# A change to a kernel

A Trainium2 kernel in raw Bass. Each change is traced through the code before it is run; then its result is given, and at the end why.

## The inputs

From the reference program:

~~~python
D_MODEL = 1024
BATCH = 1
SEQ = 512
DEPTH = 1
DEC_BATCH = 8
DEC_SEQ = 8
PAST_LEN = 1024
PAGE_SIZE = 128
SSM_WIDTH = D_MODEL // 2
SSM_GROUP = 16
SSM_GROUPS = SSM_WIDTH // SSM_GROUP
SSM_STATE = 64
N_HEADS = 8
N_KV_HEADS = 2
Q_PER_KV = N_HEADS // N_KV_HEADS
HEAD_DIM = 64
ATTN_WIDTH = N_HEADS * HEAD_DIM
KV_WIDTH = N_KV_HEADS * HEAD_DIM
WINDOW = 128
ROPE_DIM = HEAD_DIM // 4
ROPE_THETA = 500000.0
SPLITS = [SSM_WIDTH, SSM_WIDTH + ATTN_WIDTH, SSM_WIDTH + ATTN_WIDTH + KV_WIDTH,
          SSM_WIDTH + ATTN_WIDTH + 2 * KV_WIDTH, SSM_WIDTH + ATTN_WIDTH + 2 * KV_WIDTH + D_MODEL]
IN_WIDTH = SSM_WIDTH + ATTN_WIDTH + 2 * KV_WIDTH + 2 * D_MODEL
PEER_HEADS = 8
PEER_KEYS = 128
PEER_EXPERTS = PEER_KEYS * PEER_KEYS
PEER_KEY_DIM = 128
PEER_HALF = PEER_KEY_DIM // 2
PEER_TOPK = 16
PEER_BLOCK = 128
ALPHA = (2.0 * DEPTH) ** 0.25
BETA = (8.0 * DEPTH) ** -0.25
LN_EPS = 1e-5
NEG_INF = -1e30
kernel_name = "hybrid_s5_swa_peer_deepnorm_step"
~~~

The reference program's inputs, by name, type and shape:

~~~text
x_prompt: float32 [1, 512, 1024]
x_sample: float32 [8, 8, 1024]
cache_k_win: float32 [1, 8, 128, 2, 64]
cache_v_win: float32 [1, 8, 128, 2, 64]
state_ssm_re: float32 [1, 8, 32, 64]
state_ssm_im: float32 [1, 8, 32, 64]
w_in: float32 [1, 1024, 3328]
b_in: float32 [1, 3328]
ssm_a_re: float32 [1, 32, 64]
ssm_a_im: float32 [1, 32, 64]
ssm_log_dt: float32 [1, 32]
ssm_b_re: float32 [1, 32, 64, 16]
ssm_b_im: float32 [1, 32, 64, 16]
ssm_c_re: float32 [1, 32, 16, 64]
ssm_c_im: float32 [1, 32, 16, 64]
ssm_d: float32 [1, 512]
w_glu: float32 [1, 512, 2048]
b_glu: float32 [1, 2048]
attn_sinks: float32 [1, 8]
w_attn_up: float32 [1, 512, 1024]
w_out: float32 [1, 1024, 1024]
ln1_g: float32 [1, 1024]
ln1_b: float32 [1, 1024]
peer_wq: float32 [1, 1024, 1024]
peer_k1: float32 [1, 8, 128, 64]
peer_k2: float32 [1, 8, 128, 64]
peer_u: float32 [1, 16384, 1024]
peer_v: float32 [1, 16384, 1024]
ln2_g: float32 [1, 1024]
ln2_b: float32 [1, 1024]
~~~

## The kernel

This version passes the check below. Parts that the changes do not touch are left out, as marked.

~~~python
import math
from contextlib import ExitStack
import numpy as np
import concourse.bass as bass
from concourse import mybir
F32, U32 = mybir.dt.float32, mybir.dt.uint32
ALU, ACT = mybir.AluOpType, mybir.ActivationFunctionType
AX = mybir.AxisListType.X
DM, SEQ, NSEQ, STEP, PAST = 1024, 512, 8, 8, 1024
SSM, G, GC, NS = 512, 32, 16, 64
NH, NKV, HD, WIN, ROPE = 8, 2, 64, 128, 16
HP = NH // NKV
NE, KEYS, TOPK, HALF = 16384, 128, 16, 64
# ... lines 14 to 18 left out
TILES = [(0, 64)] + [(64 + 128 * j, 128) for j in range(4)]
# ... lines 20 to 23 left out
ORDER = [1, 0, 2, 3, 4]
PIECES = 8
LATER_PIECES = 6
EARLY = 72
U_PLACES = ([0, 1, 2, 3, 4, 5, 10], [0, 1, 2, 3, 10, 11], [0, 1, 2, 3] + list(range(6, 12)))
V_PLACES = ([0, 1, 2, 3, 4, 5, 6, 7, 8], [0, 1, 2, 3, 4, 5], [0, 1, 2, 3, 4, 5] + list(range(9, 15)))
V_LAG = {1: 4, 0: 4, 2: 4, 3: 4, 4: 8}
LAST_BY_VECTOR = 8
SPREAD = 184
CHOSEN_FROM, CHOSEN_TO = 50, 112
COST = {"top": (5.0, 0), "choose": (4.6, 0), "index": (5.0, 0), "sc": (0, 2.5), "s": (4.1, 1.0), "p": (2.8, 0), "pt": (0, 1.4),
        "pv": (0.4, 1.6), "qkv": (2.4, 10.3), "turn": (0, 1.2), "gs": (0, 5.5), "ga": (0, 5.5), "merge": (2.2, 8.2), "wo": (0, 3.5), "wo_last": (0, 7.0), "drain_wo": (0.7, 0),
        "ln": (6.2, 0), "xt": (0, 1.3), "wq": (0.3, 5.5), "fold": (0, 0), "wait": (4.0, 0), "final": (7.0, 0)}
DOT, V_BY_VECTOR, V_BY_TENSOR = 1.31, 1.29, 1.95
SLOT, LANDING, IN_FLIGHT = 2.6, 4.0, 4
VECTOR_BEHIND = {"qkv": 2, "s": 1, "p": 1, "pv": 1, "merge": 2, "drain_wo": 1, "ln": 1}
# ... lines 40 to 46 stand in the diff
          ("cc", 2 * GP * GC), ("k12", NH * KEYS), ("maskp", 2 * WIN),
          ("h0", 2 * GP * NSEQ), ("dskip", G * GC), ("masks", 2 * (WIN + 64)), ("rope", 5 * ROPE), ("bgs", 8), ("bga", 8), ("bglu", 16),
          ("sinkp", NH), ("sinks", NKV), ("iota", TOPK), ("bqkv", 768)]
SM, _c = {}, 0
for _n, _w in _SMALL:
    SM[_n] = (_c, _c + _w)
    _c += _w
SMC = _c
def n_slots(t):
    return 64 if t == 0 else 128
def choices(t):
    return CHOICES.get(t, [(0, 4), (4, 8)])
def part_of(t, h):
    return next(p for p, (h0, h1) in enumerate(choices(t)) if h0 <= h < h1)
def chosen(t, p):
    return sum(len(choices(o)) for o in ORDER[:ORDER.index(t)]) + p + 1
def schedule():
    gates = lambda m: [("gs", 0, m), ("ga", 0, m)]
    s = [("tables",), ("u",), ("ut",), ("uc",), ("qkv", 0), ("ca", 0), ("qkv", 1), ("ca", 1), ("wt",),
         ("turn", 0), ("turn", 1), ("ws",), ("rec",), ("k", 0), ("k", 1),
         ("ss",)] + gates(0) + gates(1) + gates(2) + gates(3)
    s += [("pvs",), ("s", 0, 0), ("p", 0, 0)] + gates(4) + gates(5) + [("pt", 0, 0), ("pv", 0, 0), ("s", 0, 1), ("p", 0, 1)] + gates(6) + gates(7)
# ... lines 69 to 78 stand in the diff
    for n in range(1, len(parts)):
# ... lines 80 to 87 stand in the diff
            mix.append(first[n])
    for m in range(8):
        mix += [[("gs", 1, m)], [("ga", 1, m)], [("merge", 1, m)]]
    mix += [[("wo", k)] for k in range(8)]
    mix += [[("drain_wo", 2, 0), ("drain_wo", 2, 1), ("wo_last", 4, 0)], [("ln", 2)], [("wo_last", 4, 1)]]
    mix += [[("drain_wo", 3, 0), ("drain_wo", 3, 1)], [("ln", 3)], [("drain_wo", 4, 0), ("drain_wo", 4, 1), ("xt", 2)], [("ln", 4)], [("xt", 3)]]
    mix += [[("wait",)], [("xt", 4)], [("wait",)]] + [[("wq", 1, h)] for h in range(8)]
    mix += [[("sc", 2, 0), ("sc", 2, 1)], [("wait",)]] + [[("top", 2, h)] for h in range(2)] + [[("choose", 2, 0)], [("index", 2, 0)]]
    tops = [[("top", 0, h)] for h in range(4)] + [[("choose", 0, 0), ("sc", 0, 1)], [("index", 0, 0)]]
    tops += [[("top", 0, h)] for h in range(4, 8)] + [[("choose", 0, 1)], [("index", 0, 1), ("fold",)]]
    cost = lambda entry: sum(sum(COST[i[0]]) for i in entry)
    rate = sum(cost(e) for e in mix + tops) / SPREAD
    slots, placed = 0, 0.0
    for t in ORDER[:2]:
        for c in range(n_slots(t) // HALF_STEP):
            s.append(("peer", t, c))
            if c == 1 and t != ORDER[0]:
                s.append(("final", ORDER[0]))
            for k in range(HALF_STEP):
# ... lines 107 to 110 left out
                while mix and placed + sum(map(cost, entries)) + cost(mix[0]) / 2 <= rate * slots:
                    entries.append(mix.pop(0))
# ... lines 113 to 116 left out
    assert not mix and not tops
    late = [[("top", 2, 2)], [("top", 2, 3), ("sc", 2, 2)], [("choose", 2, 1)], [("index", 2, 1)]]
    late += [[("top", 2, h)] for h in range(4, 8)] + [[("choose", 2, 2)], [("index", 2, 2)]]
    for t in ORDER[2:]:
        s.append(("banks", t))
        nxt = [("sc", t + 1, 0), ("sc", t + 1, 1)] + [("top", t + 1, h) for h in range(4)] + [("choose", t + 1, 0), ("index", t + 1, 0)]
        nxt += [("top", t + 1, h) for h in range(4, 8)] + [("choose", t + 1, 1), ("index", t + 1, 1)]
        for c in range(n_slots(t) // HALF_STEP):
            s.append(("peer", t, c))
            if c == 1:
                s.append(("final", ORDER[ORDER.index(t) - 1]))
# ... lines 128 to 133 left out
    s.append(("final", ORDER[-1]))
    return s
def mixer_first(items):
    out, held = [], None
    for item in items:
# ... lines 139 to 146 left out
def half_steps_behind(items, lag):
    out, held, begun, between = [], [], False, False
    for item in items:
# ... lines 150 to 169 left out
def rows_on_vector(items):
    steps = [(t, c) for t in ORDER[:2] for c in range(n_slots(t) // HALF_STEP)]
    load = []
    for engine, order in enumerate((half_steps_behind(items, VECTOR_BEHIND), mixer_first(items))):
        sums, n = [0.0] * (len(steps) + 1), -1 + engine
        for item in order:
            if item[0] == "peer" and item[1] not in ORDER[:2]:
# ... lines 177 to 197 left out
    ns = n_slots(ORDER[-1])
    return out | {(ORDER[-1], k) for k in range(ns - LAST_BY_VECTOR + 1, ns, 2)}
def item_jobs(item):
# ... lines 201 to 236 left out
    if k == "wo":
        return [(("wo", t, hf), "D", [(1, "wo", i) for i in range(8)]) for t in (2, 3) for hf in range(2)] if a[0] == 0 else []
    if k == "wo_last":
        return [(("wo", *a), "D", [(a[0] > 1, "wo", i) for i in range(8)])]
    if k == "xt":
        return [(("xt", a[0], hf), "A", []) for hf in range(2)]
    if k == "wq":
        return [(("wq", *a), "A", [(a[0], "wq", a[1])])]
    if k in ("wqf", "wql"):
        return [((k, *a), "A", [(0, "wq", a[0])])]
    if k == "sc":
        return [(("sc", a[0], side, a[1]), "S", []) for side in range(2)]
    if k == "last":
        return [(("po", a[0], hf), "P", []) for hf in range(2)]
    return []
class Plan:
    def __init__(self):
        self.items = schedule()
# ... lines 255 to 261 stand in the diff
            kinds[item[0]] = kinds.get(item[0], 0) + 1
            self.index[item] = kinds[item[0]]
            for key, who, pieces in item_jobs(item):
                if key[0] == "po":
                    bank = 6 + key[2]
                elif key[0] == "sc":
                    bank = key[2] + (4 if key[3] == 0 or key[1] < 2 else 2)
                elif at < scores:
                    bank, turn = turn % 8, turn + 1
                else:
                    bank, turn = turn % 4, turn + 1
# ... lines 273 to 282 left out
            if item[0] == "top" and item[2] + 1 == choices(item[1])[part_of(*item[1:])][1]:
                scores_read += 2
            self.passed[item] = (n, counts["D"], counts["A"], scores_read)
def hybrid_step(nc, io):
    plan = Plan()
    pieces = plan.pieces
    slot_of, nth_of, before_in_slot, holds = {}, {}, {}, {}
    ahead, late = [(0, "wq", h) for h in range(AHEAD)], [(1, "wo", i) for i in (6, 7)]
    for i, p in enumerate(pieces):
        slot = PIECES + ahead.index(p) if p in ahead else PIECES + AHEAD + late.index(p) if p in late else \
# ... lines 293 to 297 left out
    with ctx:
        def sb(name, shape, dt=F32):
            return ctx.enter_context(nc.sbuf_tensor(name, shape, dt))
        def sem(name):
            return ctx.enter_context(nc.semaphore(name))
# ... lines 303 to 306 left out
        R = sb("region", [128, 31944])
# ... lines 308 to 310 left out
        stat = sb("stat", [128, 80])
# ... lines 312 to 322 left out
        def view(at, *dims):
            v = R[:, at:at + math.prod(dims)]
            if len(dims) == 2:
                v = v.rearrange("p (a b) -> p a b", a=dims[0])
            if len(dims) == 3:
                v = v.rearrange("p (a b c) -> p a b c", a=dims[0], b=dims[1])
            if len(dims) == 4:
                v = v.rearrange("p (a b c d) -> p a b c d", a=dims[0], b=dims[1], c=dims[2])
            return v
# ... lines 332 to 352 left out
        def P_of(j, kv):
            return Pg[(2 if kv else 1) if j else 0]
        PTg = [view(3328, 2, 4, 128), view(28800, 2, 4, 128)]
        kc, vc = view(23296, NSEQ, WIN), view(23296 + 1024, NSEQ, WIN)
        sg = view(11008, 2, 8, 192)
        gateg = [view(2304, 2, 1, 192), view(23936, 2, 3, 384)]
        partg = [view(2688, 2, 192), view(30848, 2, 384)]
        mTg = [view(23296, KT, 192), view(27776, KT, 384)]
        q2P0, q2B = view(23296, NH, WIN), view(23936, NH, 384)
        def q2T(t, h):
# ... lines 363 to 369 stand in the diff
        ln1, ln2 = view(11008, 2, DM), view(18176, 2, DM)
        x1 = [view(a, DM) for a in (0, 1024, 15104, 16128, 17152)]
        early_rows = [view(15104 + 1024 * i, DM) for i in range(5)]
        ring_u = [view(5888 + 1024 * i, DM) for i in range(4)] + early_rows[0:2] + [wring[:, i, :] for i in (0, 1, 2, 3, 6, 7)]
        ring_v = [view(a, DM) for a in (9984, 20224, 21248, 22272)] + [disc[:, 0:DM], small[:, SM["h0"][0]:SM["h0"][0] + DM]] + \
                 early_rows[2:5] + [wring[:, 4 + i, :] for i in range(2)] + [view(27008 + 1024 * i, DM) for i in range(4)]
        late_place = [view(23936 + 1024 * i, 1024) for i in range(2)]
        def weights(p):
            return wring[:, slot_of[p], :] if slot_of[p] < PIECES else late_place[slot_of[p] - PIECES - AHEAD] if p[0] else \
                ring_v[AHEAD_PLACES + slot_of[p] - PIECES]
        diag = small[:, SM["bb"][0]:SM["cc"][1]].rearrange("p (a b) -> p a b", a=DIAGS)
        cand = view(13056, TOPK, TOPK)
        eq = view(13056, NH * TOPK // 2, TOPK)
        acc = view(14080, DM)
        scr = view(2048, 256)
        v16, i16f = view(2304, 2, NH, TOPK), view(2560, 2, NH, TOPK)
        top = view(2816, NH, TOPK)
        posf, ef = view(2944, 2, NH * TOPK), view(3200, 2, NH * TOPK)
        gts, gtf = view(3456, 2, 128), view(3712, 64)
        hdot, hact, aact = view(3776, 2, 128), view(4032, 2, 128), view(4288, 2, 128)
        i16 = view(4544, 2, NH, TOPK).bitcast(U32)
        pos = view(4800, NH, TOPK).bitcast(U32)
        pos2 = view(4928, 2, NH * TOPK).bitcast(U32)
        idx, idxf = view(5184, 2, 128).bitcast(U32), view(5440, 64).bitcast(U32)
# ... lines 394 to 396 left out
        filled = sem("bank_filled")
        drained = {"D": sem("bank_drained_by_vector"), "A": sem("bank_drained_by_scalar"), "S": sem("scores_read_by_vector"),
                   "P": sem("row_sums_read_by_vector")}
        w_here = [sem(f"weights_in_slot{i}") for i in range(PIECES + AHEAD + 2)]
        small_in, xT_in, caches_in, x_in, ln_in = (sem(n) for n in ("small_in", "xT_in", "caches_in", "x_in", "ln_in"))
        tables_in = sem("ssm_parameters_in")
        xT2_in, x2_in, ln2_in = sem("xT2_in"), sem("x2_in"), sem("ln2_in")
        vstep, astep, pstep = sem("vector_step"), sem("scalar_step"), sem("gpsimd_step")
        tables_ready = sem("ssm_tables_ready")
        toep_zero = sem("toeplitz_zeroed")
        kernel_ready = sem("impulse_response_ready")
        toep_in = sem("toeplitz_placed")
        states_ready, later_states = sem("chunk_states_ready"), sem("later_chunk_states_ready")
        roped = sem("rotary_done")
        scored = sem("scores_masked")
        expd_s = sem("exponentials_ready")
        inverse_s = sem("inverse_sums_ready")
        probs = sem("probabilities_ready")
        sig = sem("gates_ready")
        merged = sem("merged_part_ready")
        var_s, std_s = sem("variance_ready"), sem("deviation_ready")
# ... lines 418 to 424 stand in the diff
        dots, v_used, v_used_d = sem("u_dot_done"), sem("v_rows_used"), sem("v_rows_used_by_vector")
        act_s, a_s, diag_s = sem("gelu_ready"), sem("activation_ready"), sem("diagonal_ready")
        y_s, y_out = sem("y_tile_ready"), sem("y_stored")
        kv_out, ssm_out, win_out = sem("kv_stored"), sem("ssm_stored"), sem("cached_window_stored")
        block = ctx.enter_context(nc.Block())
        def wait_item(eng, item):
            f, d, a, sc = plan.passed[item]
            eng.wait_ge(filled, f)
            eng.wait_ge(drained["D"], d)
            eng.wait_ge(drained["A"], a)
            if sc:
                eng.wait_ge(drained["S"], sc)
# ... lines 437 to 441 left out
        for t in ORDER:
# ... lines 443 to 447 left out
        class Ring:
            def __init__(self, places):
                self.place, self.nth, self.before, holds = [], [], [], {}
                for q in range(len(on_dve)):
                    part, first = (0, 0) if q < EARLY else (1, EARLY) if q < slot_base[2] else (2, slot_base[2])
                    p = places[part][(q - first) % len(places[part])]
# ... lines 454 to 461 left out
        def _(sp):
            xv = io["xT"].rearrange("(k p) n -> p k n", p=128)
            sp.dma_start(xT[:, :, 0:192], xv[:, :, 0:192]).then_inc(xT_in, 16)
            for i, p in enumerate(pieces):
# ... lines 466 to 473 left out
                if p == (1, "gs", 5):
                    wait_item(sp, ("sc", 0, 1))
# ... lines 476 to 479 left out
                    for t in GROUPS[1]:
                        t0, tn = TILES[t]
                        sp.dma_start(x1[t][0:tn, :], io["x"][t0:t0 + tn, :]).then_inc(x2_in, 16)
# ... lines 483 to 486 left out
        def _(pool):
# ... lines 488 to 517 left out
            nc.gpsimd.tensor_tensor(st1, H[:, :, :, 0:NSEQ], a8[:, 0].unsqueeze(3).broadcast_to([128, 2, GP, NSEQ]), ALU.mult).then_inc(pstep, 1)
            nc.gpsimd.tensor_tensor(st2, H[:, 1::-1, :, 0:NSEQ], a8[:, 1].unsqueeze(3).broadcast_to([128, 2, GP, NSEQ]),
# ... lines 520 to 526 left out
            for t in GROUPS[0]:
                t0, tn = TILES[t]
                pool.dma_start(x1[t][0:tn, :], io["x"][t0:t0 + tn, :]).then_inc(x_in, 16)
            wait_item(pool, ("merge", 0, 7))
            pool.dma_start(ln1, io["lnp"].rearrange("p (a b) -> p a b", a=4)[:, 0:2, :]).then_inc(ln_in, 16)
            wait_item(pool, ("ht",))
            def place(q):
                t = next(t for t in ORDER[::-1] if slot_base[t] <= q)
                return t, q - slot_base[t], idxf if t == 0 else idx[:, ORDER.index(t) % 2, :]
            def u_row(q):
# ... lines 537 to 541 left out
                for p, (h0, h1) in enumerate(choices(t)):
                    if t and k == TOPK * h0:
                        pool.wait_ge(idx_s, chosen(t, p))
# ... lines 545 to 552 left out
            def v_row(q):
# ... lines 554 to 556 left out
                elif v_at.place[q] in range(AHEAD_PLACES, AHEAD_PLACES + AHEAD):
                    pool.wait_ge(filled, plan.filled[("wql", AHEAD - 1)])
                pool.indirect_dma_start(ring_v[v_at.place[q]], None, io["pv"],
                                        bass.IndirectOffsetOnAxis(ind[:, k:k + 1], 0)).then_inc(g_v[v_at.place[q]], 16)
            for t in ORDER:
                first, end = slot_base[t], slot_base[t] + n_slots(t)
                for q in range(first, end):
                    u_row(q)
                    if q - V_LAG[t] >= first:
# ... lines 566 to 569 left out
        def _(pe):
# ... lines 571 to 763 left out
            def do_wo(k):
                if k == 0:
                    after(("up", 1, 7))
                w = arrived(1, "wo", k)
                for t in (2, 3):
                    for hf in range(2):
                        b = enter(("wo", t, hf)) if k == 0 else bank[plan.bank[("wo", t, hf)]]
                        last = mm(b[:, :], mTg[1][:, k, rel(t):rel(t) + 128], w[:, 512 * hf:512 * hf + 512], start=k == 0, stop=k == KT - 1)
                        if k == KT - 1:
                            last.then_inc(filled, 1)
            def do_wo_last(t, hf):
                g, tn = group(t), TILES[t][1]
                after(("up" if g else "gl", g, 7))
                b = enter(("wo", t, hf))
                for k in range(KT):
                    w = arrived(g, "wo", k)
                    last = mm(b[0:tn, :], mTg[g][:, k, rel(t):rel(t) + tn], w[:, 512 * hf:512 * hf + 512], start=k == 0, stop=k == KT - 1)
# ... lines 781 to 788 stand in the diff
                        last = tr(b[:, 128 * i:128 * i + tn], x1[t][0:tn, 128 * k:128 * k + 128], ident[0:tn, 0:tn])
                    last.then_inc(filled, 1)
            def do_wq(g, h):
                c0, cn = COLS[g]
                after(("xt", GROUPS[g][-1], 1))
                b = enter(("wq", g, h))
                w = arrived(g, "wq", h).rearrange("p (k n) -> p k n", k=8)
                for k in range(KT):
                    last = mm(b[:, 0:cn], w[:, k, :], xT[:, k, c0:c0 + cn], start=k == 0, stop=k == KT - 1)
                last.then_inc(filled, 1)
            def do_wqf(h):
                after(("xt", 1, 1))
                b = enter(("wqf", h))
                w = arrived(0, "wq", h).rearrange("p (k n) -> p k n", k=8)
                for k in range(KT):
                    last = mm(b[:, 0:128], w[:, k, :], xT[:, k, 64:192], start=k == 0, stop=k == KT - 1)
                last.then_inc(filled, 1)
            def do_wql(h):
                after(("xt", 0, 1))
                b = enter(("wql", h))
                w = arrived(0, "wq", h).rearrange("p (k n) -> p k n", k=8)
                for k in range(KT):
                    last = mm(b[:, 0:64], w[:, k, :], xT[:, k, 0:64], start=k == 0, stop=k == KT - 1)
                last.then_inc(filled, 1)
# ... lines 813 to 819 stand in the diff
                    rows = slice(64 * side, 64 * side + 64)
                    b = enter(("sc", t, side, i))
                    for h in range(h0, h1):
                        last = mm(b[0:tn, 128 * (h - h0):128 * (h - h0) + 128], q2T(t, h)[rows], k12[rows, h, :],
                                  start=True, stop=True)
                    last.then_inc(filled, 1)
            def weigh(t, slots):
                tn, ns, base = TILES[t][1], n_slots(t), slot_base[t]
                for k in slots:
                    q = base + k
# ... lines 830 to 850 left out
            here = {"u": do_u, "ut": do_ut, "uc": do_uc, "wt": do_wt, "k": do_k, "ws": do_ws, "y": do_y, "ht": do_ht, "qkv": do_qkv,
                    "turn": do_turn, "ss": do_ss, "pvs": do_pvs, "s": do_s, "pt": do_pt, "pv": do_pv, "gs": do_gs, "ga": do_ga, "ups": do_ups, "merge": do_merge,
                    "wo": do_wo, "wo_last": do_wo_last, "xt": do_xt, "wq": do_wq, "wqf": do_wqf, "wql": do_wql, "sc": do_sc, "peer": do_peer, "last": do_last}
            for item in mixer_first(plan.items):
# ... lines 855 to 857 left out
        def _(dve):
            V = nc.vector
            steps = [0]
            def step(ins):
                steps[0] += 1
                ins.then_inc(vstep, 1)
                dve.wait_ge(vstep, steps[0])
# ... lines 865 to 871 left out
            def cmul(out, x, y, t1, t2):
                n = x.shape[2]
                step(V.tensor_tensor(t1, x, y[:, 0:1, :].broadcast_to([128, 2, n]), ALU.mult))
                step(V.tensor_tensor(t2, x[:, 1::-1, :], y[:, 1:2, :].broadcast_to([128, 2, n]), ALU.mult))
# ... lines 876 to 880 left out
            def small_tables():
# ... lines 882 to 885 left out
                step(V.scalar_tensor_tensor(out=w, in0=a_, scalar=1.0 / 256, in1=cx[:, 7, 0:1, :].broadcast_to([128, 2, GP]),
# ... lines 887 to 902 left out
                step(V.tensor_tensor(wk, a_, tb[:, 1:2, :].broadcast_to([128, 2, GP]), ALU.mult))
# ... lines 904 to 907 left out
                def over_c(x):
                    return x.unsqueeze(2).broadcast_to([128, GP, GC])
# ... lines 910 to 921 left out
                step(V.tensor_copy(a8[:, 0], pw[:, 0:1, :, 8].broadcast_to([128, 2, GP])))
                step(V.tensor_scalar(a8[:, 1, 0, :], pw[:, 1, :, 8], -1.0, None, ALU.mult))
                step(V.tensor_copy(a8[:, 1, 1, :], pw[:, 1, :, 8]))
            def outer(out0, out1, x, powers, hf, n, sign):
                g = slice(8 * hf, 8 * hf + 8)
                t1, t2 = T1[:, :, 0:n, :], T2[:, :, 0:n, :]
                X = [x[:, r, g, :].unsqueeze(2).broadcast_to([128, 8, n, GC]) for r in range(2)]
                Q = [powers[r][:, g, :].unsqueeze(3).broadcast_to([128, 8, n, GC]) for r in range(2)]
# ... lines 930 to 937 left out
            def do_tables():
# ... lines 939 to 942 left out
                step(V.tensor_copy(H[:, :, :, 0:NSEQ], s("h0", 2, GP, NSEQ)))
# ... lines 944 to 948 left out
            def do_k(hf):
# ... lines 950 to 952 left out
                step(V.tensor_tensor(eye_d[0:GC], s("dskip", G, GC)[0:GC], ident[0:GC, 0:GC].unsqueeze(1).broadcast_to([GC, G, GC]), ALU.mult))
# ... lines 954 to 968 left out
            def do_qkv(t):
# ... lines 970 to 978 left out
                cos, sin = (rope[0:tn, t, r, :].unsqueeze(1).broadcast_to([tn, 10, 8]) for r in range(2))
# ... lines 980 to 986 left out
            def softmax_begin(scores, sink, width, st):
                mx, ex = (stat[:, 8 * i:8 * i + width] for i in range(2))
                step(V.tensor_reduce(mx, scores, AX, ALU.max))
# ... lines 990 to 992 left out
            def softmax_end(n, scores, width, st):
                ex, sm, rs = (stat[:, 8 * i:8 * i + width] for i in range(1, 4))
                dve.wait_ge(expd_s, n)
                step(V.tensor_reduce(sm, scores, AX, ALU.add))
                step(V.tensor_tensor(sm, sm, ex, ALU.add))
                V.reciprocal(rs, sm).then_inc(inverse_s, 1)
                dve.wait_ge(inverse_s, n)
            masks, maskp = s("masks", 2, WIN + 64), s("maskp")
            def do_ss():
# ... lines 1002 to 1006 left out
                sk = stat[:, 60:64]
                step(V.tensor_copy(sk.rearrange("p (a b) -> p a b", a=2), s("sinks").unsqueeze(2).broadcast_to([128, 2, 2])))
# ... lines 1009 to 1018 left out
            def do_s(j, kv):
                P = P_of(j, kv)
                for hf in range(2):
# ... lines 1022 to 1025 left out
                    if j == 0:
                        step(V.memset(o[:, :, 0:128], NEG))
                        drain(("s", j, kv, hf), V.scalar_tensor_tensor(
                            out=o[:, :, 128:256], in0=b[:, :].rearrange("p (a n) -> p a n", a=2)[:, :, 128:256], scalar=HD ** -0.5,
                            in1=maskp[:, 128:256].unsqueeze(1).broadcast_to([128, 2, 128]), op0=ALU.mult, op1=ALU.add))
                    else:
                        drain(("s", j, kv, hf), V.scalar_tensor_tensor(
                            out=o, in0=b[:, :].rearrange("p (a n) -> p a n", a=2), scalar=HD ** -0.5,
                            in1=maskp.unsqueeze(1).broadcast_to([128, 2, 256]), op0=ALU.mult, op1=ALU.add))
# ... lines 1035 to 1046 left out
            def do_merge(g, m):
# ... lines 1048 to 1051 left out
                gt, q = gateg[g][:, m % 2, :, :], partg[g]
                s_gate, a_gate = (gt[:, 0], gt[:, 1]) if g else (sg[:, 0, m], sg[:, 1, m])
                b = full(("gl", g, m))
                dve.wait_ge(drained["A"], plan.drained[("gb", g, m)][1])
                half = V.scalar_tensor_tensor(out=q[:, 0], in0=b[:, 0:cn], scalar=s("bglu")[:, m:m + 1], in1=gt[:, 2 if g else 0],
                                              op0=ALU.add, op1=ALU.mult)
                if g == 0:
                    step(half)
                    step(V.tensor_tensor(q[:, 0], q[:, 0], s_gate, ALU.mult))
                    drain(("gl", g, m), V.tensor_tensor(mTg[g][:, m, :], q[:, 0], a_gate, ALU.add))
                    return
                drain(("gl", g, m), half)
                step(V.tensor_tensor(q[:, 0], q[:, 0], s_gate, ALU.mult))
                b = full(("up", g, m))
# ... lines 1066 to 1076 stand in the diff
                step(V.reciprocal(stat[0:tn, 78:79], stat[0:tn, 79:80]))
                for hf in range(2) if halves else ():
                    a = slice(512 * hf, 512 * hf + 512)
                    step(V.scalar_tensor_tensor(out=r[:, a], in0=r[:, a], scalar=mv[:, 0:1], in1=ln[0:tn, 0, a], op0=ALU.subtract, op1=ALU.mult))
                    V.scalar_tensor_tensor(out=out[:, a], in0=r[:, a], scalar=stat[0:tn, 78:79], in1=ln[0:tn, 1, a],
                                           op0=ALU.mult, op1=ALU.add).then_inc(halves, 1)
                if halves:
                    return
                step(V.scalar_tensor_tensor(out=r, in0=r, scalar=mv[:, 0:1], in1=ln[0:tn, 0, :], op0=ALU.subtract, op1=ALU.mult))
                return V.scalar_tensor_tensor(out=out, in0=r, scalar=stat[0:tn, 78:79], in1=ln[0:tn, 1, :], op0=ALU.mult, op1=ALU.add)
            def wo_half(t, hf):
                tn, half = TILES[t][1], slice(512 * hf, 512 * hf + 512)
                b = full(("wo", t, hf))
                drain(("wo", t, hf), V.scalar_tensor_tensor(out=x1[t][0:tn, half], in0=x1[t][0:tn, half], scalar=ALPHA,
                                                            in1=b[0:tn, :], op0=ALU.mult, op1=ALU.add))
# ... lines 1092 to 1102 stand in the diff
                    steps[0] += 1
                    ins.then_inc(vstep, 1)
                    return steps[0]
                def done_with(n):
                    dve.wait_ge(vstep, n)
                sides, part = range(2), part_of(t, h)
                h0, h1 = choices(t)[part]
                sc = [full(("sc", t, side, part))[0:tn, 128 * (h - h0):128 * (h - h0) + 128] for side in sides]
                va, vb = ([v16[0:tn, side, h, c:c + 8] for side in sides] for c in (0, 8))
                ia, ib = ([i16[0:tn, side, h, c:c + 8] for side in sides] for c in (0, 8))
                left = [scr[0:tn, 128 * side:128 * side + 128] for side in sides]
                best = [begun(V.max(out=va[side], in_=sc[side])) for side in sides]
                for side in sides:
                    done_with(best[side])
                    begun(V.max_index(out=ia[side], in_max=va[side], in_values=sc[side]))
                out = []
                for side in sides:
                    ins = V.match_replace(out=left[side], in_to_replace=va[side], in_values=sc[side], imm_value=-3.0e38)
                    if h == h1 - 1:
# ... lines 1122 to 1125 left out
                for side in sides:
                    if h == h1 - 1:
                        dve.wait_ge(drained["S"], plan.drained[("sc", t, side, part)][1])
# ... lines 1129 to 1135 left out
                sums = begun(V.tensor_tensor(cand[0:tn], v16[0:tn, 0, h, :].unsqueeze(2).broadcast_to([tn, TOPK, TOPK]),
                                             v16[0:tn, 1, h, :].unsqueeze(1).broadcast_to([tn, TOPK, TOPK]), ALU.add))
# ... lines 1138 to 1140 left out
                done_with(begun(V.max(out=top[0:tn, h, 0:8], in_=cd)))
                replaced = begun(V.match_replace(out=rest, in_to_replace=top[0:tn, h, 0:8], in_values=cd, imm_value=-3.0e38))
                begun(V.max_index(out=pos[0:tn, h, 0:8], in_max=top[0:tn, h, 0:8], in_values=cd))
                done_with(replaced)
                step(V.max(out=top[0:tn, h, 8:16], in_=rest))
                step(V.max_index(out=pos[0:tn, h, 8:16], in_max=top[0:tn, h, 8:16], in_values=rest))
            def lookup(t, part, side):
                tn = TILES[t][1]
                h0, h1 = choices(t)[part]
                nh, nk, heads, half = h1 - h0, TOPK * (h1 - h0), slice(h0, h1), slice(TOPK * h0, TOPK * h1)
                same = eq[0:tn, 0:nk]
                of_heads = same.rearrange("p (h k) a -> p h k a", h=nh)
                step(V.tensor_tensor(same, posf[0:tn, side, half].unsqueeze(2).broadcast_to([tn, nk, TOPK]),
                                     s("iota")[0:tn].unsqueeze(1).broadcast_to([tn, nk, TOPK]), ALU.is_equal))
                step(V.tensor_tensor(of_heads, of_heads, i16f[0:tn, side, heads].unsqueeze(2).broadcast_to(
                                     [tn, nh, TOPK, TOPK]), ALU.mult))
                step(V.tensor_reduce(ef[0:tn, side, half], same, AX, ALU.add))
            def do_choose(t, part):
                n, tn = ORDER.index(t), TILES[t][1]
                h0, h1 = choices(t)[part]
                nh, heads, half = h1 - h0, slice(h0, h1), slice(TOPK * h0, TOPK * h1)
                gt = gts[0:tn, n % 2, half].rearrange("p (h k) -> p h k", h=nh)
                p64 = pos[0:tn, heads].rearrange("p h k -> p (h k)")
                V.tensor_tensor(gt, top[0:tn, heads], top[0:tn, heads, 0:1].broadcast_to([tn, nh, TOPK]), ALU.subtract).then_inc(sc_s, 1)
                step(V.tensor_scalar(pos2[0:tn, 0, half], p64, 4, None, ALU.logical_shift_right))
                step(V.tensor_scalar(pos2[0:tn, 1, half], p64, 15, None, ALU.bitwise_and))
                step(V.tensor_copy(posf[0:tn, :, half], pos2[0:tn, :, half]))
                step(V.tensor_copy(i16f[0:tn, :, heads], i16[0:tn, :, heads]))
                lookup(t, part, 0)
            def do_index(t, part):
                n, tn = ORDER.index(t), TILES[t][1]
                h0, h1 = choices(t)[part]
                nh, half = h1 - h0, slice(TOPK * h0, TOPK * h1)
                gt = gts[0:tn, n % 2, half].rearrange("p (h k) -> p h k", h=nh)
# ... lines 1175 to 1187 stand in the diff
                return slot_base[t] // STEP_SLOTS + c + 1
            def gated(t, c):
                n = ORDER.index(t)
                gt = gtf if t == 0 else gts[:, n % 2, :]
                dve.wait_ge(act_s, groups_to(t, c))
                k = slice(STEP_SLOTS * c, STEP_SLOTS * c + STEP_SLOTS)
                V.tensor_tensor(aact[:, n % 2, k], hact[:, n % 2, k], gt[:, k], ALU.mult).then_inc(a_s, 1)
            def add_row(t, k):
                n, q = ORDER.index(t), slot_base[t] + k
                if not on_dve[q]:
# ... lines 1198 to 1200 left out
                if t > 1 and not any(on_dve[slot_base[t]:q]):
                    step(V.tensor_scalar(acc, x1[t], ALPHA, None, ALU.mult))
# ... lines 1203 to 1211 left out
            def do_peer(t, c):
                n, base = ORDER.index(t), slot_base[t]
# ... lines 1214 to 1217 left out
                for k in range(HALF_STEP * c, HALF_STEP * c + HALF_STEP):
                    q = base + k
                    dve.wait_ge(g_u[u_at.place[q]], 16 * u_at.nth[q])
                    V.tensor_tensor_reduce(out=ring_u[u_at.place[q]], in0=ring_u[u_at.place[q]], in1=first_banks[:, :] if t > 1 else x1[t], scale=1.0, scalar=0.0,
                                           op0=ALU.mult, op1=ALU.add, accum_out=hdot[:, n % 2, k:k + 1]).then_inc(dots, 1)
                    if k >= STEP_SLOTS:
                        if k % STEP_SLOTS == 0:
                            gated(t, k // STEP_SLOTS - 1)
                        if t != ORDER[-1]:
                            add_row(t, k - STEP_SLOTS)
            def do_last(t):
                gated(t, n_slots(t) // STEP_SLOTS - 1)
                for k in range(n_slots(t) - (LAST_BY_VECTOR if t == ORDER[-1] else STEP_SLOTS), n_slots(t)):
                    add_row(t, k)
            def do_final(t):
# ... lines 1233 to 1235 left out
                for hf in range(2):
                    half = slice(512 * hf, 512 * hf + 512)
                    if t == ORDER[-1]:
                        dve.wait_ge(v_used_d, by_dve[-1])
                        drain(("po", t, hf), V.tensor_tensor(x1[t][0:tn, half], acc[:, half], bank[6 + hf][0:tn, :], ALU.add))
                        continue
                    drain(("po", t, hf), V.scalar_tensor_tensor(out=x1[t][0:tn, half], in0=x1[t][0:tn, half], scalar=ALPHA,
                                                                in1=bank[6 + hf][0:tn, :], op0=ALU.mult, op1=ALU.add))
                if t == ORDER[-1]:
                    layer_norm(x1[t][0:tn, :], x1[t][0:tn, :], tn, ln2, y_s)
                    return
                layer_norm(x1[t][0:tn, :], x1[t][0:tn, :], tn, ln2).then_inc(y_s, 1)
            here = {"tables": do_tables, "ca": do_ca, "k": do_k, "rec": do_rec, "qkv": do_qkv, "ss": do_ss, "pvs": do_pvs,
                    "s": do_s, "p": do_p, "pv": do_pv, "ups": do_ups, "merge": do_merge, "drain_wo": do_drain_wo, "ln": do_ln, "top": do_top, "choose": do_choose,
                    "index": do_index,
                    "peer": do_peer, "last": do_last, "final": do_final}
            for item in half_steps_behind(plan.items, VECTOR_BEHIND):
# ... lines 1253 to 1255 left out
        def _(act):
            S = nc.scalar
            steps = [0]
            def step(ins):
                steps[0] += 1
                ins.then_inc(astep, 1)
                act.wait_ge(astep, steps[0])
# ... lines 1263 to 1341 left out
            def exponentials(n, scores, width):
                act.wait_ge(scored, n)
                S.activation(stat[:, 8:8 + width], stat[:, 8:8 + width], ACT.Exp)
                for i in range(width):
                    last = S.activation(scores[:, i, :], scores[:, i, :], ACT.Exp, bias=stat[:, i:i + 1])
                last.then_inc(expd_s, 1)
            def scaled(n, scores, width):
                act.wait_ge(expd_s, n)
                act.wait_ge(inverse_s, n)
                for i in range(width):
                    last = S.activation(scores[:, i, :], scores[:, i, :], ACT.Copy, scale=stat[:, 24 + i:25 + i])
# ... lines 1353 to 1366 left out
            def do_pt(j, kv):
                n, PT = plan.items.index(("pt", j, kv)), PTg[group(j + 1)]
                act.wait_ge(filled, max(plan.filled[k] for k in (("so",), *[("o", *i[1:]) for i in plan.items[:n] if i[0] == "pv"])))
# ... lines 1370 to 1396 left out
            def deviation(tn):
                norms[0] += 1
                S.activation(stat[0:tn, 48:49], ident[0:tn, 0:1], ACT.Sqrt)
                act.wait_ge(var_s, norms[0])
                S.activation(stat[0:tn, 79:80], stat[0:tn, 78:79], ACT.Sqrt).then_inc(std_s, 1)
            def do_ln(t):
                deviation(TILES[t][1])
            def do_xt(t):
                t0, tn = TILES[t]
                for hf in range(2):
                    b = full(("xt", t, hf))
                    drain(("xt", t, hf), copy(xT[:, 4 * hf:4 * hf + 4, t0:t0 + tn], b[:, :].rearrange("p (k n) -> p k n", k=4)[:, :, 0:tn]))
            def do_wq(g, h):
                if h == 0 or (g == 0 and h == AHEAD):
                    wait_item(act, ("ln", GROUPS[g][-1]))
# ... lines 1412 to 1415 left out
            def do_wqf(h):
                b = full(("wqf", h))
                drain(("wqf", h), copy(q2T(1, h), b[:, 0:128]))
            def do_wql(h):
                b = full(("wql", h))
                drain(("wql", h), copy(q2T(0, h), b[:, 0:64]))
            def do_choose(t, part):
                n, tn = ORDER.index(t), TILES[t][1]
                h0, h1 = choices(t)[part]
                half = slice(TOPK * h0, TOPK * h1)
                act.wait_ge(sc_s, chosen(t, part))
                S.activation(gts[0:tn, n % 2, half], gts[0:tn, n % 2, half], ACT.Exp).then_inc(sce_s, 1)
# ... lines 1428 to 1434 stand in the diff
                    copy(bank[hf], x1[t][:, half]).then_inc(x1_banks, 1)
# ... lines 1436 to 1441 stand in the diff
                act.dma_start(gtf[64:128, :], gts[0:64, n % 2, 64:128]).then_inc(fold_in, 16)
                act.dma_start(x1[0][64:128, :], x1[0][0:64, :]).then_inc(fold_in, 16)
            diag_slot = []
            def groups_to(t, c):
                return slot_base[t] // STEP_SLOTS + c + 1
            def diagonals(t, slots):
                n, tn, base = ORDER.index(t), TILES[t][1], slot_base[t]
                eye = s("fold") if t == 0 else ident
                act.wait_ge(a_s, groups_to(t, slots[0] // STEP_SLOTS))
                for k in slots:
# ... lines 1452 to 1459 left out
            def do_peer(t, c):
                n, base = ORDER.index(t), slot_base[t]
# ... lines 1462 to 1471 left out
            def do_final(t):
                t0, tn = TILES[t]
                deviation(tn)
                act.wait_ge(y_s, ORDER.index(t) + 1)
                if t != ORDER[-1]:
                    act.dma_start(io["y"][t0:t0 + tn, :], x1[t][0:tn, :]).then_inc(y_out, 16)
                    return
                act.dma_start(io["y"][t0:t0 + tn, 0:512], x1[t][0:tn, 0:512]).then_inc(y_out, 16)
                act.wait_ge(y_s, ORDER.index(t) + 2)
                act.dma_start(io["y"][t0:t0 + tn, 512:1024], x1[t][0:tn, 512:1024]).then_inc(y_out, 16)
            here = {"tables": do_tables, "u": do_u, "ut": do_ut, "uc": do_uc, "wt": do_wt, "k": do_k, "ws": do_ws, "y": do_y, "ht": do_ht,
                    "turn": do_turn, "ss": do_ss, "pvs": do_pvs, "s": do_s, "p": do_p, "pt": do_pt, "gs": do_gs, "ga": do_ga, "merge": do_merge,
                    "ln": do_ln, "xt": do_xt, "wq": do_wq, "wqf": do_wqf, "wql": do_wql, "choose": do_choose, "fold": do_fold, "banks": do_banks, "peer": do_peer, "last": do_last,
                    "final": do_final}
            for item in half_steps_behind(plan.items, {"turn": 1, "s": 1, "p": 1, "pt": 1, "gs": 1, "ga": 1, "merge": 1, "ln": 1, "xt": 1, "wq": 1}):
# ... lines 1487 to 1494 left out
def packed_inputs(I):
# ... lines 1496 to 1506 left out
    wo, wpq = kmaj(f("w_out")), kmaj(f("peer_wq"))
    cols = lambda w, m: w[:, :, 128 * m:128 * m + 128]
    cut = {"u": lambda i: cols(wu, i), "q": lambda i: wq[:, 2 * i:2 * i + 2], "kv": lambda i: wkv[:, 4 * i:4 * i + 4],
# ... lines 1510 to 1512 left out
           "wo": lambda i: wo[:, i], "wq": lambda i: cols(wpq, i)}
# ... lines 1514 to 1522 left out
    for t, (t0, tn) in enumerate(TILES):
# ... lines 1524 to 1528 left out
    for hf in range(2):
        b, st = 4 * hf + row // 32, row % 8
        masks[:, hf, :WIN][st[:, None] < np.arange(WIN)[None, :]] = 0.0
        new = np.arange(64)[None, :]
        masks[:, hf, WIN:][(new // 8 == b[:, None]) & (new % 8 <= st[:, None])] = 0.0
    rep = lambda v: np.broadcast_to(v, (128, v.size))
# ... lines 1535 to 1539 left out
    parts = {
        "ident": np.eye(128, dtype=np.float32), "fold": np.tile(np.eye(64, dtype=np.float32), (2, 1)),
        "are": pairs(f("ssm_a_re")), "aim": pairs(f("ssm_a_im")),
        "ldt": pairs(np.broadcast_to(f("ssm_log_dt")[:, None], (G, NS))),
# ... lines 1544 to 1546 left out
        "maskp": maskp, "masks": masks, "rope": rope, "h0": np.stack([pairs(re), pairs(im)], 1),
        "bu": per(bu), "bgs": per(bgs), "bga": per(bga), "bglu": per(f("b_glu")),
        "sinkp": rep(sinks), "sinks": sink_rows, "dskip": rep(f("ssm_d")), "iota": rep(np.arange(TOPK, dtype=np.float32)),
# ... lines 1550 to 1557 left out
    return {k: np.ascontiguousarray(v) for k, v in out.items()}
OUTS = {"y": (TOK, DM), "kwp": (WIN, 128), "vwp": (WIN, 128), "kws": (NSEQ, WIN, 128), "vws": (NSEQ, WIN, 128),
        "ssm": (128, 2 * GP * (1 + NSEQ))}
def kernel(**inputs):
# ... lines 1562 to 1565 left out
    for name, a in packed_inputs(inputs).items():
        arrays["in_" + name] = a
        io[name] = nc.dram_tensor("in_" + name, a.shape, mybir.dt.from_np(a.dtype), kind="ExternalInput").ap()
    for name, shape in OUTS.items():
# ... lines 1570 to 1577 left out
~~~

## The check

Each version is built for the chip and then run in the instruction-level simulator with its race detector on. The run must end, and the outputs must be finite and agree with the reference within bounds. A version can fail by a data race, a semaphore race, a deadlock, NaN or inf, wrong values, a read of memory that it has not written, or a refusal by the build. The simulator fills memory that was never written with NaN and refuses most reads of bytes that still belong to an earlier tile. The race detector takes semaphore waits and drains, with what follows from them, as order. Queue order serves between TensorE's matmuls and transposes, except in the row-tile case below; on another engine it does not order a compute instruction's write after an earlier compute instruction's read, whatever the distance. It also counts as data races, when nothing orders them, two engines on one PSUM bank and 32-partition quadrant, reads included; two matmuls from different row tiles of one tiling mode into one bank and quadrant; and two Pool instructions in which different Q7 cores both read or both write the same 16 partitions, the cores being counted from each operand's start partition. A wait on an engine's compute instruction covers its earlier compute instructions. Most reads of SBUF or PSUM bytes last written under another tensor's name are refused, padding included.

## Change 1, to the kernel above

~~~diff
--- before.py
+++ after.py
@@ -40,7 +40,7 @@
 DIAGS = 8
 STEP_SLOTS = 4
 HALF_STEP = 2
-CHOICES = {1: [(0, 2), (2, 4), (4, 8)], 2: [(0, 2), (2, 4), (4, 8)]}
+CHOICES = {1: [(0, 1), (1, 4), (4, 8)], 2: [(0, 2), (2, 4), (4, 8)]}
 AHEAD = 2
 AHEAD_PLACES = 7
 _SMALL = [("bu", 4), ("ident", 128), ("fold", 64), ("are", GP), ("aim", GP), ("ldt", GP), ("bb", 2 * GP * GC),
@@ -69,10 +69,10 @@
     s += [("pt", 0, 1), ("pv", 0, 1)] + [("ups", 0, m) for m in range(8)] + [("y", 0), ("y", 1), ("ht",)]
     s += [("merge", 0, m) for m in range(8)]
     wo = lambda t, hf: [("wo_last", t, hf), ("drain_wo", t, hf)]
-    s += wo(1, 0) + wo(1, 1) + [("ln", 1), ("wo_last", 0, 0), ("xt", 1)] + [("wqf", h) for h in range(AHEAD)] + [("sc", 1, 0), ("wo_last", 0, 1)]
-    s += [("top", 1, 0), ("top", 1, 1), ("choose", 1, 0), ("index", 1, 0), ("drain_wo", 0, 0), ("drain_wo", 0, 1), ("ln", 0), ("xt", 0)] + [("wql", h) for h in range(AHEAD)]
+    s += wo(1, 0) + wo(1, 1) + [("ln", 1), ("wo_last", 0, 0), ("xt", 1), ("wqf", 0), ("sc", 1, 0), ("wqf", 1), ("wo_last", 0, 1)]
+    s += [("top", 1, 0), ("choose", 1, 0), ("index", 1, 0), ("drain_wo", 0, 0), ("drain_wo", 0, 1), ("ln", 0), ("xt", 0)] + [("wql", h) for h in range(AHEAD)]
     s += [("wq", 0, 2), ("wq", 0, 3), ("sc", 1, 1)] + [("wq", 0, h) for h in range(4, 8)]
-    first = [[("top", 1, 2)], [("top", 1, 3)], [("choose", 1, 1), ("sc", 1, 2)], [("index", 1, 1)]]
+    first = [[("top", 1, 1)], [("top", 1, 2)], [("top", 1, 3)], [("choose", 1, 1), ("sc", 1, 2)], [("index", 1, 1)]]
     first += [[("top", 1, h)] for h in range(4, 8)] + [[("choose", 1, 2)], [("index", 1, 2), ("sc", 0, 0)]]
     parts = [(j, kv) for j in range(1, 4) for kv in range(2)]
     attention = [[("qkv", 2)], [("qkv", 3)], [("qkv", 4)], [("turn", 2), ("turn", 3), ("turn", 4)], [("s", *parts[0])], [("p", *parts[0]), ("s", *parts[1])]]
@@ -80,8 +80,8 @@
         attention.append([("pt", *parts[n - 1]), ("p", *parts[n])])
         attention.append([("pv", *parts[n - 1])] + ([("s", *parts[n + 1])] if n + 1 < len(parts) else []))
     attention += [[("pt", *parts[-1])], [("pv", *parts[-1])]]
-    mix = [first[0], attention[0], first[1], first[2], attention[1], first[3]]
-    first, attention = first[4:], attention[2:]
+    mix = first[:5] + attention[:2]
+    first, attention = first[5:], attention[2:]
     for n, entry in enumerate(attention):
         mix.append(entry)
         if n < len(first):
@@ -255,7 +255,7 @@
         self.on_vector = rows_on_vector(self.items)
         self.filled, self.drained, self.before, self.bank = {}, {}, {}, {}
         self.passed, self.index, self.pieces, self.last_use = {}, {}, [], {}
-        scores = self.items.index(("sc", ORDER[0], 0))
+        scores = self.items.index(("wo_last", 0, 1))
         scores_read = 0
         last, n, counts, turn, kinds = {}, 0, {"D": 0, "A": 0, "S": 0, "P": 0}, 0, {}
         for at, item in enumerate(self.items):
@@ -363,7 +363,7 @@
             if t > 1:
                 return q2B[:, h, rel(t):rel(t) + TILES[t][1]]
             if t == 1 and h < AHEAD:
-                return view(2304 + 128 * h, 128)
+                return view(25856 if h else 2304, 128)
             if t == 1 and h > 4:
                 return view(25472 + 128 * (h - 5), 128)
             return q2P0[:, h, :] if t else hgT[:, h // 2, 64 * (h % 2):64 * (h % 2) + 64]
@@ -418,7 +418,8 @@
         x1_s = sem("x1_tile_ready")
         x1_banks = sem("x1_tile_in_first_banks")
         sc_s, sce_s = sem("top_scores_ready"), sem("top_exponentials_ready")
-        idx_s = sem("expert_indices_ready")
+        idx_s, norm_s = sem("expert_indices_ready"), sem("gates_normalised")
+        x1_half = sem("first_x1_tile_half_ready")
         fold_in = sem("folded_sample_in")
         g_u = [sem(f"u_rows_in{i}") for i in range(len(ring_u))]
         g_v = [sem(f"v_rows_in{i}") for i in range(len(ring_v))]
@@ -781,8 +782,11 @@
                 last.then_inc(filled, 1)
             def do_xt(t):
                 tn = TILES[t][1]
-                pe.wait_ge(x1_s, plan.index[("ln", t)])
+                if t != ORDER[0]:
+                    pe.wait_ge(x1_s, plan.index[("ln", t)] - 1)
                 for hf in range(2):
+                    if t == ORDER[0]:
+                        pe.wait_ge(x1_half, hf + 1)
                     b = enter(("xt", t, hf))
                     for i in range(4):
                         k = 4 * hf + i
@@ -813,7 +817,7 @@
             def do_sc(t, i):
                 g, tn = group(t), TILES[t][1]
                 h0, h1 = choices(t)[i]
-                for h in (h1 - 2, h1 - 1):
+                for h in range(max(h0, h1 - 2), h1):
                     after(("wqf", h) if t == 1 and h < AHEAD else ("wq", g, h))
                 k12 = s("k12", NH, KEYS)
                 for side in range(2):
@@ -1066,11 +1070,13 @@
                 step(V.tensor_tensor(q[:, 1], b[:, 0:cn], a_gate, ALU.mult))
                 drain(("up", g, m), V.tensor_tensor(mTg[g][:, m, :], q[:, 0], q[:, 1], ALU.add))
             norms = [0]
-            def layer_norm(out, r, tn, ln, halves=None):
+            def half_stats(r, tn, hf):
+                step(V.bn_stats(stat[0:tn, 64 + 6 * hf:70 + 6 * hf], r[:, 512 * hf:512 * hf + 512]))
+            def layer_norm(out, r, tn, ln, halves=None, stats=True):
                 norms[0] += 1
                 st, mv = stat[0:tn, 64:76], stat[0:tn, 76:78]
-                for hf in range(2):
-                    step(V.bn_stats(st[:, 6 * hf:6 * hf + 6], r[:, 512 * hf:512 * hf + 512]))
+                for hf in range(2) if stats else ():
+                    half_stats(r, tn, hf)
                 step(V.bn_aggr(mv, st))
                 V.tensor_scalar(stat[0:tn, 78:79], mv[:, 1:2], EPS, None, ALU.add).then_inc(var_s, 1)
                 dve.wait_ge(std_s, norms[0])
@@ -1092,11 +1098,17 @@
             def do_drain_wo(t, hf):
                 dve.wait_ge(x2_in if t > 1 else x_in, 16 * len(GROUPS[group(t)]))
                 wo_half(t, hf)
+                if t == ORDER[0]:
+                    half_stats(x1[t], 128, hf)
             def do_ln(t):
                 dve.wait_ge(ln_in, 16)
                 tn = TILES[t][1]
+                if t == ORDER[0]:
+                    layer_norm(x1[t], x1[t], tn, ln1, x1_half, stats=False)
+                    dve.wait_ge(x1_half, 2)
+                    return
                 layer_norm(x1[t][0:tn, :], x1[t][0:tn, :], tn, ln1).then_inc(x1_s, 1)
-                dve.wait_ge(x1_s, plan.index[("ln", t)])
+                dve.wait_ge(x1_s, plan.index[("ln", t)] - 1)
             def top_keys(t, h):
                 tn = TILES[t][1]
                 def begun(ins):
@@ -1175,13 +1187,14 @@
                 lookup(t, part, 1)
                 step(V.scalar_tensor_tensor(out=ef[0:tn, 0, half], in0=ef[0:tn, 0, half], scalar=float(KEYS), in1=ef[0:tn, 1, half],
                                             op0=ALU.mult, op1=ALU.add))
-                step(V.tensor_copy(idx[0:tn, n % 2, half], ef[0:tn, 0, half]))
+                V.tensor_copy(idx[0:tn, n % 2, half], ef[0:tn, 0, half]).then_inc(idx_s, 1)
+                dve.wait_ge(idx_s, chosen(t, part))
                 dve.wait_ge(sce_s, chosen(t, part))
                 sm, rs = stat[0:tn, 32:32 + nh], stat[0:tn, 40:40 + nh]
                 step(V.tensor_reduce(sm, gt, AX, ALU.add))
                 step(V.reciprocal(rs, sm))
-                V.tensor_tensor(gt, gt, rs.unsqueeze(2).broadcast_to([tn, nh, TOPK]), ALU.mult).then_inc(idx_s, 1)
-                dve.wait_ge(idx_s, chosen(t, part))
+                V.tensor_tensor(gt, gt, rs.unsqueeze(2).broadcast_to([tn, nh, TOPK]), ALU.mult).then_inc(norm_s, 1)
+                dve.wait_ge(norm_s, chosen(t, part))
             def do_top(t, h):
                 top_keys(t, h)
             def groups_to(t, c):
@@ -1428,7 +1441,7 @@
             def do_banks(t):
                 f, d, a, sc = plan.passed[("banks", t)]
                 act.wait_ge(drained["D"], d)
-                act.wait_ge(x1_s, plan.index[("ln", t)])
+                act.wait_ge(x1_s, plan.index[("ln", t)] - 1)
                 act.wait_ge(dots, slot_base[t])
                 for hf in range(2):
                     half = slice(512 * hf, 512 * hf + 512)
@@ -1436,6 +1449,7 @@
             def do_fold():
                 n = ORDER.index(0)
                 act.wait_ge(idx_s, chosen(0, 1))
+                act.wait_ge(norm_s, chosen(0, 1))
                 act.dma_start(idxf[0:64, :], idx[0:64, n % 2, 0:64]).then_inc(fold_in, 16)
                 act.dma_start(idxf[64:128, :], idx[0:64, n % 2, 64:128]).then_inc(fold_in, 16)
                 act.dma_start(gtf[0:64, :], gts[0:64, n % 2, 0:64]).then_inc(fold_in, 16)
~~~

### Trace

1. The hunks, in order.
 - `CHOICES[1]` becomes `[(0, 1), (1, 4), (4, 8)]`; tile 2 keeps its cuts.
 - `schedule`: "wqf",0 then "sc",1,0 then "wqf",1; one "top" before the first "choose"; `first` gains ("top",1,1); the `mix` start is reordered.
 - `Plan`: `scores` moves from ("sc",1,0) to ("wo_last",0,1).
 - `q2T(1,1)`: R columns 2432..2559 become 25856..25983.
 - New semaphores `norm_s`, `x1_half`.
 - PE `do_xt`: tile 1 waits `x1_half`, others `x1_s` minus one.
 - PE `do_sc`: loop from `max(h0, h1 - 2)`.
 - DVE `half_stats`, `layer_norm(stats=)`, `do_drain_wo`, `do_ln`.
 - DVE `do_index`: `idx_s` moves to the index copy; `norm_s` marks the gates.
 - ACT `do_banks` and `do_fold` waits.

2. Choice counts. Tile 1 has three parts before and after, so `chosen(1,p)` is 1, 2, 3; `chosen(0,p)` is 4, 5; tile 2 gives 6, 7, 8. `part_of(1,1)` is 1. For part 0, nh = 1, nk = 16: `eq[0:tn, 0:16]` rearranges with h=1, legal. For part 1, nh = 3, nk = 48, within eq's 64 rows. The reduction `sm` is stat 32..34 and `rs` 40..42, disjoint. A PSUM bank for three heads uses 384 of 512 columns. Shapes close.

3. Pool's gather trigger: `if t and k == TOPK * h0: pool.wait_ge(idx_s, chosen(t, p))`. For tile 1 the waits fall at k = 0, 16, 64. Index columns 0..15, 16..63, 64..127 are written by `V.tensor_copy(idx[...half]...).then_inc(idx_s, 1)`. The columns match the parts.

4. Does anything else use `idx_s` as proof of gates? Readers of the finished gates in `gts` are `gated` on DVE and the fold on ACT. `gated` runs on DVE, where `dve.wait_ge(norm_s, chosen(t, part))` has already stood at the end of `do_index`. Its schedule position matters: `gated(1,0)` is reached in `do_peer` at k = 4, reading gt columns 0..3 of part 0, whose "index" precedes the peer items. A later group, say c = 4, reads columns 16..19 of part 1 and needs index(1,1) earlier on DVE. The fold waits both semaphores; `norm_s` at 5 covers all gates of tile 0. Order closes if index(1,1) is placed in time.

5. Placement of index(1,1). `mix` starts top 1,1; top 1,2; top 1,3; choose+sc; index; then attention. Costs are 5, 5, 5, 4.6+2.5, 5, total 27.1. `rate` is (sum of costs)/184; the earlier version put two attention entries in between (qkv twice, 12.7 each), so its fourth peer entry came at 5+12.7+5+4.6+2.5+12.7+5 = 47.5. The new one comes sooner. Pool needs index(1,1) for q = 16; DVE at peer c = 8 needs row 16. The rows requested run ahead, yet the index item lies earlier in the same in-order schedule than before, while the first cut lost one head, so the rows guaranteed fall from 32 to 16. Does cumulative 27.1 at the rate arrive before slot 16? The total includes 64 gates/ups-like items: gs and ga 16 × 5.5 = 88, merge 8 × 10.4 = 83, wo 28, wq 8 × 5.8 = 46, tops 16+ × 5, attention near 38+60, and more: about 600, so rate is about 3.3 per slot or above. By slot 8, 26 are due. Half of the last cost is forgiven, so index(1,1), at threshold 27.1 − 2.5 = 24.6, lands near slot 8, which is ahead of DVE's read of row 16. Pool's rows for V lag by 4 and need nothing further. No cycle follows there.

6. ("sc",1,2) now rides with choose(1,1), before all of attention. It needs q2T(1,4..7) from ("wq",0,4..7), which stand in `s` before the peer loop. PE `after(("wq", g, h))` for h = 6, 7 closes it. Scores banks: `bank = key[2] + (4 if key[3] == 0 or key[1] < 2 else 2)`, so all three tile 1 parts use banks 4 and 5. Part 2 must wait for part 1's read: that is taken by `enter`, with the "S" count. The DVE releases part 1 in top(1,3) at `h == h1 - 1`, where h1 = 4; part 0 is released in top(1,0) since h1 = 1. In Plan, `item[2] + 1 == choices(...)[...][1]` gives the same items for `scores_read`. sc(1,2) stands after top(1,3). It closes.

7. sc(1,1) needs part 0's read, in top(1,0), and follows it in `s`. `do_sc` for part 0 now waits only head 0: `range(max(0, -1), 1)` = {0}. Without the max, h = −1 would appear, so the line is needed. Part 1: {2, 3}, which are ("wq",0,2) and ("wq",0,3). Head 1 of part 1 comes from ("wqf",1), drained by ACT earlier than wq 2; the ACT count is cumulative, so waiting for a later ACT drain covers it. Closes.

8. Bank turn-over. `elif at < scores: bank = turn % 8` formerly ended at sc(1,0). Now ("wo_last",0,1) is the cut. Between sc(1,0) and wo_last(0,1) stands ("wqf",1), which is still allotted `turn % 8`, as sc(1,0) uses 4 and 5. Could wqf(1) take bank 4 or 5? `last`-user tracking gives each job a wait on its bank's previous holder, presumably through `before`, and that part lies in omitted lines. If wqf(1) took bank 4 while sc(1,0) held it, PE would wait on "S" from top(1,0), a later item on DVE with no dependence on wqf(1): top(1,0) follows sc(1,0), so no cycle.

9. Which banks do they take? Before it, wo_last(0,0) and xt's two jobs and wqf(0) also use turn % 8. If wo_last(0,0) sits in bank 4 or 5, sc(1,0) waits for drain_wo(0,0), which on DVE comes after top(1,0), choose and index. top(1,0) needs sc(1,0): that is a cycle. Job order after wo_last(1,0), (1,1): wo_last(0,0)=T, xt=T+1, T+2, wqf(0)=T+3, wqf(1)=T+4. The old code had the same T for wo_last(0,0), so T mod 8 is unaltered there and passes; the items before it are unchanged. wqf(1) moves after sc but keeps number T+4, and wo_last(0,1) now falls to turn % 4 with T+5, as before. A later bank 4 or 5 holder after sc is the only change: wqf(1) in 4 or 5 merely waits. For wo_last(0,1), the bank (T+5) mod 4 is as before.

10. DVE order under `VECTOR_BEHIND`. Delayed "drain_wo" and "ln" by half-steps apply to peer stages; here in `s` before peers, `begun` governs. half_stats(1, hf) writes stat 64..75 inside `do_drain_wo(1, hf)`, directly before `ln(1)`, with a step wait. Is the drained x1 visible to `bn_stats`? `drain(...)` in `wo_half` increments `drained["D"]`; whether it waits itself is in lines 865 to 871. In the passing `do_ln`, the first `bn_stats` follows the `drain`s of wo_half with no other covering wait, so the helper must supply it.

11. Norm in halves: `layer_norm(x1[t], x1[t], tn, ln1, x1_half, stats=False)` with r = x1 in place. Per half a `step` then an increment of `x1_half`; out[a] writes over r[a] with the step's wait ahead. Half 1's columns are disjoint. bn_aggr reads both stats. PE xt half 0 reads columns 0..511 (k 0..3) after `x1_half` ≥ 1. ACT `deviation` reads stat 78 after `var_s`. Other x1[1] readers: Peer and `do_final` on DVE, after its wait of 2, and Pool/ACT none; `do_banks` is for t > 1.

12. `x1_s` counts: ln(1) has index 1; ln(0) 2 → 1; ln(2) 3 → 2; the increments are ln(0)=1, ln(2)=2. Equal. Are there other waits on `x1_s` in omitted lines? `final` and `do_wq` on ACT use `wait_item(("ln", ...))`, not x1_s. The fold copies x1[0] after idx_s ≥ 4+1, all DVE work later than ln(0). Closes.

13. New place 25856..25983. q2T(1,h>4) occupies 25472 + 128·(h−5): h 5..7 gives 25472..25855. So 25856 is next. `gateg[1]` is view(23936, 2, 3, 384): 23936..26239, which covers it, as it covers 25472 too. `late_place` is 23936..25983: the second ends exactly at 25983, also covering 25472..25855. `q2B` 23936..27007 also covers. `mTg[0]` is 23296..24831, disjoint; kc, vc end at 25343.

14. Why move it? 2304..2431 and 2432..2559 lie in `v16` (2304..2559, side 0 then side 1). `top(1,0)` writes v16 while wqf(1) now is drained possibly later and head 1 is read by sc(1,1) after top(1,0), so the move avoids that. Head 0 at 2304 is read by sc(1,0) before top writes v16: `full(sc)` covers it.

15. Who later overwrites 25856? Group 1 gates: ACT's do_gs(1, m) writes gateg[1], row m % 2: row 0 is 23936..25087, row 1 is 25088..26239. Slot 2 of row 1 is 25856..26239, the "gb" term, and slot 1 is 25472..25855. So q2T(1,5..7) sits in the a_gate slot and q2T(1,1) in the gb slot. The first gate writes there are at ("ga",1,1)/merge(1,1), after all attention and sc(1,2). Does ACT wait? ACT waits for fills of its own gate job, issued on PE after sc(1,1) and sc(1,2), and PE's completion is in order, so the fill covers them. For q2T(1,1) reading sc(1,1) is earlier than any gs(1). Closes.

16. Who used 25856 before? Group 0: `PTg[1]` starts 28800, ring_v places end at 22272+1024 = 23296 or start at 27008; `sg` is 11008..14079. T1, T2, Pg, H and other views are in lines 332 to 352. 25472..25855 was written at wq(0,5..7), after drain of wo_last(0,*); 25856 is now written at wqf(1), earlier than drain_wo(0). P for j = 0 and tables' scratch ended with attention 0 and the merge, and mTg[0] must still be live only up to 24831. partg[0] 2688 and hgT are elsewhere. ACT wqf(1) follows xt(1), hence ln(1), after all merges on DVE and PE. SSM work ended at ("ht",).

17. `late_place` second block (24960..25983) is loaded by SP for (1,"wo",7). SP's printed wait `if p == (1, "gs", 5): wait_item(sp, ("sc", 0, 1))` protects by program order: wo pieces come after gs 5 in `pieces`. sc(0,1) comes in `tops`, after sc(1,1). Closes too.

18. The reuse of stat 64..75: `softmax` uses 0..31 and 60..63, index 32..47, deviation 48; nothing in between drain_wo(1,0) and ln(1). With `half_stats` of hf 0 before drain hf 1, ACT reads nothing there. Writes on DVE after earlier reads are covered by step waits.

19. The `idx_s` wait before `sce_s`, then `norm_s`: `dve.wait_ge(idx_s, chosen)` matches DVE increments in order. ACT's choose waits `sc_s`, in the same part order. For the next top of the same tile, ia/ib and `ef` are stepped. `gts` gates of tile 2 reuse row 0, after tile 1's last `gated` in do_last? ORDER index of 2 is 2, row 0; choose(2,0) comes while tile 0 runs, as before.

20. The forecast. The riskiest new accesses are q2T(1,1) at 25856, closed by PE order and SP's wait on ("sc",0,1), and Pool's gather of rows from 16 on, closed by `idx_s` 2 with index(1,1) forecast near slot 8. The remaining doubt lies in omitted views and in the bank bookkeeping around wqf(1). No printed line yields a failure, so a pass is expected.

Verdict before the run: it passes the check (chance of passing: 72 in 100).

### Result

The version passed the check. It also gave the right result on a Trainium2 chip.

## Why change 1 passed

A near version failed with a data race:

~~~text
RaceCondition: Single-core race (core 0)
WRITE(region) without proper synchronization with prior op READ(region) which is DVE instruction #340, but this WRITE is only synchronized with DVE instructions through #334.
Prior Instruction I-10164 : DVE MatchReplace out=[dt.float32@region_set+2176:[[31944, 128], [1, 128]]] in=[dt.float32@region_set+2432:[[31944, 128], [1, 8]], dt.float32@bank5_set:[[512, 128], [1, 128]]] imm_value=-3e+38  update:S[scores_read_by_vector]++1
[cut]
~~~

From that version to this one:

~~~diff
--- before.py
+++ after.py
@@ -364,5 +364,5 @@
                 return q2B[:, h, rel(t):rel(t) + TILES[t][1]]
             if t == 1 and h < AHEAD:
-                return view(2304 + 128 * h, 128)
+                return view(25856 if h else 2304, 128)
             if t == 1 and h > 4:
                 return view(25472 + 128 * (h - 5), 128)
~~~

The riskiest place is the home of tile 1's head 1. `v16` is `view(2304, 2, NH, TOPK)`, so side 1 fills columns 2432..2559, exactly what `view(2304 + 128 * h, 128)` gives head 1.

The schedule now puts ("wqf", 1) after ("sc", 1, 0), whose one-head part no longer needs head 1. ("top", 1, 0) can therefore run on the Vector engine while `do_wqf(1)` copies on the Scalar engine. Nothing orders that copy after top's use of `v16`, and sc(1,1) would still need head 1 after top has overwritten its columns.

The near version's message fits. DVE #340, a MatchReplace with in at 2432 of 8 elements, bank 5 and an increment of `scores_read_by_vector`, is side 1 of top(1,0), part 0. The later write was ordered only through #334. The message does not name the writer, but the one line that differs moves only head 1's columns, which `do_wqf(1)` alone writes through `q2T`, so it is that copy.

`return view(25856 if h else 2304, 128)` moves head 1 to 25856..25983, away from `v16`. Head 0 may stay: sc(1,0) reads it before top writes `v16`, which `full(("sc", ...))` orders. In the kernel before the change both wqf came before sc(1,0), giving head 1 the same protection. The rule is the checker's: a compute instruction's write needs a wait or an explicit drain, or what follows from them, covering another instruction's earlier read of the same columns.

The trace in hindsight. Step 14 decided it, naming the `v16` overlap and the late drain; steps 13 and 15 checked the new place.

Step 5 is false twice. "64 gates/ups-like items": the mix holds 8 gs, 8 ga and 8 merge, 24 in all. "about 600, so rate is about 3.3 per slot or above": the printed costs sum to 553.3, or 3.01 per slot. By slot 8 that is 24.1, below the 24.6 needed, so index(1,1) comes about slot 9, still ahead of row 16.

Two smaller claims are also false, without harm. Step 11's "Pool/ACT none" overlooks `do_final(1)` on ACT, which later stores `x1[1]`, behind `y_s`. Step 12 says that `final` on ACT uses `wait_item`; the printed `do_final` there waits on `var_s` and `y_s`, and of the two only `do_wq` uses `wait_item`.

Steps 5, 8, 10 and 16 lean on left-out lines: the placing loop, `before`, `drain` and the views. The pass settles those doubts for the simulator, and the chip run gave the right result.

To carry over. When a schedule change lets a producer run after a consumer that used to follow it, recheck every scratch range that shares the producer's columns, for late writes after reads as well as for lost data.
